# A change to a kernel

A Trainium2 kernel in Tile for eight cores. Each change is traced through the code before it is run; then its result is given, and at the end why.

## The inputs

From the reference program:

~~~python
D_MODEL = 1024
BATCH = 1
SEQ = 1024
DEPTH = 1
HEAD_DIM = 64
N_Q_HEADS = 8
N_KV_HEADS = 2
Q_PER_KV = N_Q_HEADS // N_KV_HEADS
ATTN_WIDTH = N_Q_HEADS * HEAD_DIM
KV_WIDTH = N_KV_HEADS * HEAD_DIM
WINDOW = 128
BLOCK = 128
N_BUCKETS = 32
MAX_DISTANCE = 128
SSM_HEAD_DIM = 64
SSM_HEADS = 8
SSM_GROUPS = 2
HEADS_PER_GROUP = SSM_HEADS // SSM_GROUPS
SSM_WIDTH = SSM_HEADS * SSM_HEAD_DIM
D_STATE = 128
CONV_K = 4
CHUNK = 128
XBC_WIDTH = SSM_WIDTH + 2 * SSM_GROUPS * D_STATE
MIX_WIDTH = ATTN_WIDTH + SSM_WIDTH
IN_WIDTH = ATTN_WIDTH + 2 * KV_WIDTH + SSM_WIDTH + XBC_WIDTH + SSM_HEADS
D_FF = -(-8 * D_MODEL // (3 * 256)) * 256
EPS = 1e-6
kernel_name = "hymba_swa_sink_ssd_adaln_block"
_first_inputs = setup_float32
_narrow_inputs = setup_float32
~~~

The reference program's inputs, by name, type and shape, before any split over the cores:

~~~text
x: bfloat16 [1, 1024, 1024]
c: bfloat16 [1, 1024]
ada_w: bfloat16 [1, 1024, 6144]
ada_b: bfloat16 [1, 6144]
norm1: bfloat16 [1, 1024]
w_in: bfloat16 [1, 1024, 2312]
conv_w: bfloat16 [1, 4, 1024]
conv_b: bfloat16 [1, 1024]
dt_bias: bfloat16 [1, 8]
A_log: bfloat16 [1, 8]
D_skip: bfloat16 [1, 8]
sinks: bfloat16 [1, 8]
attn_out_norm: bfloat16 [1, 512]
ssm_out_norm: bfloat16 [1, 512]
w_o: bfloat16 [1, 1024, 1024]
norm2: bfloat16 [1, 1024]
w_gate_up: bfloat16 [1, 1024, 5632]
w_down: bfloat16 [1, 2816, 1024]
rel_bias: bfloat16 [32, 8]
final_norm: bfloat16 [1024]
~~~

## The kernel

This version passes the check below. Parts that the changes do not touch are left out, as marked.

~~~python
from contextlib import ExitStack
import ml_dtypes
import numpy as np
from concourse import bass, mybir
from concourse.libnrt import (
    TRN2_NUM_CORES_PER_NODE as NODE,
    PhysicalAddress,
    get_dma_mask_from_physical,
    logical_to_physical_core_id,
)
I32 = mybir.dt.int32
BF, F16, F32 = mybir.dt.bfloat16, mybir.dt.float16, mybir.dt.float32
F = mybir.ActivationFunctionType
A = mybir.AluOpType
AX = mybir.AxisListType.X
EPS = 1e-6
NEG = -1.0e30
ALL8 = ("core_a", "core_b", "hbm")
def input_shard_spec():
    return {
        "c": (None, ALL8),
        "ada_w": (None, ALL8, None),
# ... lines 23 to 31 left out
def _bucket(dist):
    n = np.maximum(dist, 0)
    large = 16 + (np.log(np.maximum(n, 1) / 16) / np.log(128 / 16) * 16).astype(np.int32)
    return np.where(n < 16, n, np.minimum(large, 31)).astype(np.int32)
def _consts():
    bf = ml_dtypes.bfloat16
    mats = np.zeros((128, 512), np.float32)
    i = np.arange(128)
    mats[:, 0:128] = np.eye(128)
    mats[:, 128:256] = i[:, None] <= i[None, :]
    mats[i, 256 + 127 - i] = 1.0
    mats[:, 384:512] = i[:, None] > i[None, :]
    onehot = np.zeros((33, 384), np.float32)
    j = np.arange(384)
# ... lines 46 to 51 left out
    for r in range(8):
        p = r // 2
        row = np.zeros(16, np.float32)
        row[0] = NEG if p == 0 else 0.0
        row[1] = 0.0 if p == 0 else 1.0
        for q in range(3):
            row[2 + q] = 1.0 if q < p else 0.0
            row[5 + q] = 0.0 if q < p else 1.0
        row[8 + 2 * p] = row[9 + 2 * p] = 1.0
        flags[r] = row
    return mats.astype(bf), onehot.astype(bf), flags
def _phys(lg, n4):
    return logical_to_physical_core_id(lg, n4, trn_type="TRN2")
# ... lines 65 to 70 left out
        def route(rank, base=base, n4=n4, me=me):
            to = _phys(base + rank, n4)
            pa = PhysicalAddress.from_phys(to)
            return dict(pid=pa.pnc, routing_id=pa.rid, dma_engine_mask=get_dma_mask_from_physical(me, to))
        def incoming(rank, base=base, n4=n4, me=me):
            return bin(get_dma_mask_from_physical(_phys(base + rank, n4), me)).count("1")
        yield r, route, incoming
def kernel(tc, ins, outs):
    nc = tc.nc
    V, S, G, T = nc.vector, nc.scalar, nc.gpsimd, nc.tensor
    mats_np, oh_np, flags_np = _consts()
    mats_d = nc.inline_tensor(mats_np, name="mats_const")
    oh_d = nc.inline_tensor(oh_np, name="onehot_const")
    flags_d = nc.inline_tensor(flags_np, name="flags_const")
    out = outs[0]
    ins = {k: v[:] for k, v in ins.items()}
    EXPLN, TANH = "natural_log_exp_and_others", "exp_and_others"
    ET = mybir.EngineType
    es = ExitStack()
    with es:
        cp = es.enter_context(tc.sbuf_pool(name="cp", bufs=1))
        wk = es.enter_context(tc.sbuf_pool(name="wk", bufs=2))
        pp = es.enter_context(tc.psum_pool(name="pp", bufs=8))
        dp = es.enter_context(tc.tile_pool(name="dp", bufs=1, space=bass.MemoryType.DRAM))
        def ps(shape, dt=F32, name="ps"):
            return pp.tile(shape, dt, name=name, tag="b")
        def ct(shape, dt, name, tag=None):
            return cp.tile(shape, dt, name=name, tag=tag or name)
        def after(a, *bs):
            for b in bs:
                tc.add_manual_dep(
                    a.ins,
                    b.ins.name,
                    mybir.DependencyInfo(mybir.DependencyClass.Sync, mybir.DependencyReason.DATA),
                    reason="order",
                )
# ... lines 107 to 125 left out
        c_in = ct([128, 1], BF, "c_in")
        mats = ct([128, 512], BF, "mats")
        row = lambda ap, n: ap.rearrange("o (r f) -> (o r) f", r=n)
        nc.scalar.dma_start(out=c_in[:], in_=ins["c"].rearrange("o (p f) -> p (o f)", f=1))
        nc.scalar.dma_start(out=ada[:, 1024:2048], in_=ins["ada_w"][0, :, 1024:2048])
        queue = [nc.sync.dma_start(out=ada[:, 0:1024], in_=ins["ada_w"][0, :, 0:1024])]
        S.preload_act_table_set(EXPLN)
        relb = ct([33, 4], BF, "relb")
        V.memset(relb[:], 1.0)
        oh = ct([33, 384], BF, "oh")
        nc.scalar.dma_start(out=oh[:], in_=oh_d[:, :])
        nc.scalar.dma_start(out=relb[0:32, :], in_=ins["rel_bias"])
        def ld(dst, src, depth=2, gate=None):
            d = nc.sync.dma_start(out=dst, in_=src)
            if len(queue) >= depth:
                after(d, queue[-depth])
            if gate is not None:
                after(d, gate)
            queue.append(d)
        pid = nc.sync.partition_id()
        par = pid % 2
        p0 = pid // 2
        prA = ct([56, 128], BF, "prA")
        G.dma_start(out=prA[48:56, :], in_=row(ins["norm1"], 8))
        gpar = nc.gpsimd.partition_id() % 2
        vpar = nc.vector.partition_id() % 2
        xt = ct([128, 3, 1024], BF, "xt")
        ld(xt[:, 1, :], ins["x"][0, bass.ds(p0 * 256, 128), :], 8)
        ld(xt[:, 2, :], ins["x"][0, bass.ds(p0 * 256 + 128, 128), :], 8)
        ld(xt[:, 0, :], ins["x"][0, bass.ds((p0 * 256 + 896) % 1024, 128), :], 8)
        ld(mats[:, 0:128], mats_d[:, 0:128], 8)
        nc.sync.dma_start(out=prA[0:48, :], in_=row(ins["ada_b"], 48))
        prB = ct([20, 128], BF, "prB")
        cwx = ins["conv_w"][0, :, bass.ds(gpar * 256, 256)].rearrange("k (u f) -> k u f", u=2)
        G.dma_start(out=prB[0:8, :], in_=cwx)
        cwb = ins["conv_w"][0].rearrange("k (s f) -> k s f", f=256)[:, 2:4, bass.ds(gpar * 128, 128)]
        G.dma_start(out=prB[8:16, :], in_=cwb)
        cbx = ins["conv_b"][0, bass.ds(gpar * 256, 256)].rearrange("(u f) -> u f", u=2)
        cbb = ins["conv_b"][0].rearrange("(s f) -> s f", f=256)[2:4, bass.ds(gpar * 128, 128)]
        G.dma_start(out=prB[16:18, :], in_=cbx)
        G.dma_start(out=prB[18:20, :], in_=cbb)
        ident = mats[:, 0:128]
        triu = mats[:, 128:256]
        anti = mats[:, 256:384]
        slow = mats[:, 384:512]
        kz = ct([128, 2, 384], F16, "kz")
        V.memset(kz[:], 0.0)
        eps = ct([128, 1], F32, "eps")
        V.memset(eps[:], EPS)
        ones1 = ct([1, 128], BF, "ones1")
        V.memset(ones1[:], 1.0)
        ones16 = ct([128, 256], F16, "ones16")
        V.memset(ones16[:], 1.0)
        nhalf = ct([128, 4], F32, "nhalf")
        G.memset(nhalf[:], -0.5)
        onesf = ct([128, 128], F32, "onesf")
        V.memset(onesf[:], 1.0)
        def rstd(dst, ms):
            n = ms.shape[-1]
            l = wk.tile([128, 4], F32, name="lnr")
            S.activation(l[:, 0:n], ms, F.Ln, bias=eps[:])
            S.activation(dst, l[:, 0:n], F.Exp, scale=-0.5)
        def rsq(dst, ms):
            G.tensor_tensor(dst, ms, nhalf[:, 0 : ms.shape[-1]], A.pow)
        def sum_eps(dst, src, wgt, scale=1.0):
            j_ = wk.tile([128, 256], BF, name="sj")
            V.tensor_tensor_reduce(j_[:, 0 : src.shape[-1]], src, wgt, scale, EPS, A.mult, A.add, dst)
        ce = ct([128, 1], F32, "ce")
        cond = ct([128, 1], F16, "cond")
        S.activation(ce[:], c_in[:], F.Exp, scale=-1.0)
        hrow = ct([1, 16], BF, "hrow")
        hnames = ("dt_bias", "A_log", "D_skip", "sinks")
        for n in range(2):
            nc.scalar.dma_start(out=hrow[:, 4 * n : 4 * n + 4], in_=ins[hnames[n]])
        V.tensor_scalar(ce[:], ce[:], 1.0, None, A.add)
        V.reciprocal(ce[:], ce[:])
        V.tensor_tensor(cond[:], ce[:], c_in[:], A.mult)
        kzf = kz[:].rearrange("p e f -> p (e f)")
        def warm(*ns):
            p_ = ps([128, 512], name="warm")
            for n in ns:
                T.matmul(p_[:, 0:n], kzf[:, 0:128], kzf[:, 0:n], start=True, stop=True)
        warm(512, 512, 512)
        pm = ps([128, 16], name="pm")
        for j in range(16):
            T.matmul(pm[:, j : j + 1], ada[:, j * 128 : j * 128 + 128], cond[:], start=True, stop=True)
        pf = ps([4, 384], name="pf")
        T.matmul(pf[:], relb[:], oh[:], start=True, stop=True)
        warm(512, 512, 512, 512)
        prC = ct([12, 128], BF, "prC")
        m1 = ct([128, 16], F32, "m1")
        m1_ready = V.tensor_copy(m1[:], pm[:])
        s_ = sem()
        n1 = cc.remote_dma_broadcast_einops(ag1[:], m1[:], remote_sem=s_, repeat="R p f -> S p R f")
        cc.wait_inc(s_, n1, acquire=[ag1[:]])
        fb = ct([4, 384], BF, "fb")
        fdr = dp.tile([4, 384], BF, name="fdr")
        sq = ct([128, 1024], BF, "sq")
        sqv = ct([128, 1024], BF, "sqv", "diag")
        ss = ct([128, 4], F32, "ss")
        rs = ct([128, 3], F32, "rs")
        def square_v(dst, src, acc):
            V.tensor_tensor_reduce(dst, src, src, 1.0 / 1024, 0.0, A.mult, A.add, acc)
        square_v(sqv[:], xt[:, 2, :], ss[:, 2:3])
        V.tensor_copy(fb[:], pf[:])
        G.dma_start(out=fdr[:], in_=fb[:])
        id16 = ct([128, 128], F16, "id16")
        G.tensor_copy(id16[:], ident)
        bias = ct([128, 4, 256], BF, "bias")
        fd = fdr[:]
        win_ap = bass.AP(tensor=fd.tensor, offset=fd.offset + 1, ap=[[1, 128], [384, 4], [1, 256]])
        win = ins["w_in"][0].rearrange("(k p) c -> p k c", p=128)
        wx = ct([128, 8, 512], BF, "wx")
        wq = ct([128, 8, 384], BF, "wq")
        wv = ct([128, 8, 64], BF, "wv")
        wz = ct([128, 8, 260], BF, "wz")
        ld(wx[:, :, 0:256], win[:, :, bass.ds(par * 256 + 1280, 256)], 8, gate=m1_ready)
        flags = ct([128, 16], F32, "flags")
        nc.sync.dma_start(out=flags[:], in_=flags_d[bass.ds(pid, 1), :, :].rearrange("o p f -> (o p) f"))
        ld(wz[:, :, 256:260], win[:, :, bass.ds(par * 4 + 2304, 4)], 8)
        ld(wx[:, :, 256:384], win[:, :, bass.ds(par * 128 + 1792, 128)], 8)
        for n in range(2, 4):
            nc.sync.dma_start(out=hrow[:, 4 * n : 4 * n + 4], in_=ins[hnames[n]])
        ld(mats[:, 128:512], mats_d[:, 128:512], 4)
        ld(wq[:, :, 0:256], win[:, :, bass.ds(par * 256, 256)], 4)
        ld(wq[:, :, 256:320], win[:, :, bass.ds(par * 64 + 512, 64)], 4)
        ld(bias[:], win_ap, 4)
        ld(wx[:, :, 384:512], win[:, :, bass.ds(par * 128 + 2048, 128)], 3)
        ld(ada[:, 2048:4096], ins["ada_w"][0, :, 2048:4096], 3)
        ld(wv[:], win[:, :, bass.ds(par * 64 + 640, 64)], 3)
        ld(wz[:, :, 0:256], win[:, :, bass.ds(par * 256 + 768, 256)], 3)
        wo = ct([128, 4, 1024], BF, "wo")
        wov = ins["w_o"][0]
        def load_mid(gate):
            ld(ada[:, 4096:6144], ins["ada_w"][0, :, 4096:6144], 3, gate=gate)
            nc.sync.dma_start(out=prC[0:2, :], in_=row(ins["attn_out_norm"], 2))
            nc.sync.dma_start(out=prC[2:4, :], in_=row(ins["ssm_out_norm"], 2))
            nc.sync.dma_start(out=prC[4:12, :], in_=row(ins["norm2"], 8))
            wo_parts = [(wo[:, f, :], wov[bass.ds(par * 256 + o, 128), :]) for f, o in ((1, 128), (0, 0), (3, 640), (2, 512))]
            late_loads.extend(wo_parts[0:2])
            load_wg0()
            for part in wo_parts[:1:-1]:
                ld(*part, 4)
        wgu_in = ins["w_gate_up"][0].rearrange("(k p) c -> p k c", p=128)
        wg = ct([128, 8, 1408], BF, "wg")
        wu = ct([128, 8, 1408], BF, "wu")
        wdv = ins["w_down"][0].rearrange("(t p) d -> p t d", p=128)
        fnb = ct([128, 1024], BF, "fnb")
        fn_ap = ins["final_norm"]
        late_loads = []
        for o, n in ((0, 256), (256, 256), (512, 512), (1024, 384)):
            c_ = slice(o, o + n)
            for ks in ((slice(0, 6), slice(6, 8)) if o == 256 else (slice(0, 8),)):
                late_loads.append((wg[:, ks, c_], wgu_in[:, ks, bass.ds(par * 1408 + o, n)]))
            late_loads.append((wu[:, :, c_], wgu_in[:, :, bass.ds(par * 1408 + 2816 + o, n)]))
        wg0 = late_loads.pop(0)
        load_wg0 = lambda: ld(*wg0, 4)
        late_loads.reverse()
        def load_more(n, gate=None, depth=2):
            for _ in range(min(n, len(late_loads))):
                dst, src = late_loads.pop()
                ld(dst, src, depth, gate=gate)
                gate = None
        ptp = ps([128, 56], BF, "ptp")
        T.transpose(ptp[:], prA[:], mats[0:56, 0:56])
        ptb = ps([128, 20], BF, "ptb")
        T.transpose(ptb[:], prB[:], mats[0:20, 0:20])
        warm(512, 512, 256)
        S.activation(sq[:], xt[:, 1, :], F.Square, scale=1.0 / 32, accum_out=ss[:, 1:2])
        S.activation(sq[:], xt[:, 0, :], F.Square, scale=1.0 / 32, accum_out=ss[:, 0:1])
        pc = ct([128, 56], F32, "pc")
        V.tensor_copy(pc[:], ptp[:])
        pcb = ct([128, 20], F32, "pcb")
        V.tensor_copy(pcb[:], ptb[:])
        diag = ct([128, 20, 128], BF, "diag")
        def taps(u, e=V):
            for k in range(5):
                c_ = 16 + u if k == 4 else 2 * k + u if u < 2 else 6 + 2 * k + u
                e.tensor_scalar(diag[:, 4 * k + u, :], ident, pcb[:, c_ : c_ + 1], 0.5, A.mult, A.mult)
        mod = ct([128, 48], F32, "mod")
        a1 = ct([128, 8], F32, "a1")
        V.tensor_reduce(mod[:, 0:16], ag1[:].rearrange("p r j -> p j r"), AX, A.add)
        V.tensor_tensor(mod[:, 0:16], mod[:, 0:16], pc[:, 0:16], A.add)
        rstd(rs[:], ss[:, 0:3])
        dgx = ct([128, 3, 128], F16, "dgx")
        for t in (1, 2):
            V.tensor_scalar(dgx[:, t, :], ident, rs[:, t : t + 1], None, A.mult)
        S.activation(dgx[:, 0, :], ident, F.Copy, scale=rs[:, 0:1])
        V.scalar_tensor_tensor(a1[:], mod[:, 8:16], 1.0, pc[:, 48:56], A.add, A.mult)
        triuf = ct([128, 128], F32, "triuf")
        taps(0, G)
        taps(1, G)
        G.tensor_copy(triuf[:], triu)
        taps(2, G)
        hT = ct([128, 8, 384], F16, "hT")
        pxt = []
        for k in range(8):
            p_ = ps([128, 384], name="pxt")
            for t in (1, 2, 0):
                o = t * 128
                T.matmul(p_[:, o : o + 128], xt[:, t, k * 128 : k * 128 + 128], dgx[:, t, :], start=True, stop=True)
            pxt.append(p_)
        for k in range(8):
            if k % 2 == 0:
                V.tensor_scalar(hT[:, k, :], pxt[k][:], a1[:, k : k + 1], mod[:, k : k + 1], A.mult, A.add)
            else:
                S.activation(hT[:, k, :], pxt[k][:], F.Identity, bias=mod[:, k : k + 1], scale=a1[:, k : k + 1])
        def b2(ap):
            return ap.unsqueeze(1).to_broadcast([128, 2, 4])
        def jr(ap):
            return ap.rearrange("p (j r) -> p j r", r=4)
        def b64(ap, n=4):
            return ap.unsqueeze(2).to_broadcast([128, n, 64])
        def hv(ap):
            return ap.rearrange("p (r d) -> p r d", d=64)
# ... lines 341 to 343 left out
        def kproj_mm(k0, k1, a=0, b=256):
            if k0 == 0:
                pk[a] = ps([128, 256], name="pk")[:, 0 : b - a]
            for k in range(k0, k1):
                T.matmul(pk[a], wq[:, k, 256:384], hT[:, k, a:b], start=k == 0, stop=k == 7)
        def kproj_out(a=0, b=256):
            S.activation(kz[0:64, 0, a:b], pk[a][0:64, :], F.Copy)
            S.activation(kz[64:128, 1, a:b], pk[a][64:128, :], F.Copy)
        def qproj(j, us=(0, 1)):
            pq = at[j].setdefault("pq", {})
            for u in us:
                pq[u] = ps([128, 128], name="pq")
                for k in range(8):
                    T.matmul(
                        pq[u][:],
                        wq[:, k, u * 128 : u * 128 + 128],
                        hT[:, k, 128 + j * 128 : 256 + j * 128],
                        start=k == 0,
                        stop=k == 7,
                    )
        def qproj_out(j):
            pq = at[j]["pq"]
            for u in range(2):
                S.activation(qT[:, u, j * 128 : j * 128 + 128], pq[u][:], F.Copy, scale=0.125)
        bias0 = ct([128, 4, 256], BF, "bias0")
        sb = ct([128, 4, 256], F32, "sb")
        xbT = ct([128, 4, 264], F16, "xbT")
        px = {}
        def x_mm(u, k, a=0, b=259):
            T.matmul(px[u][:, a:b], wx[:, k, u * 128 : u * 128 + 128], hT[:, k, 125 + a : 125 + b], start=k == 0, stop=k == 7)
        def x_out(u, a=0, b=259, e=V):
            if a == 0:
                V.tensor_scalar(xbT[:, u, 0:3], px[u][:, 0:3], flags[:, 1:2], None, A.mult)
                a = 3
            if e is S:
                S.activation(xbT[:, u, a:b], px[u][:, a:b], F.Copy)
            else:
                V.tensor_copy(xbT[:, u, a:b], px[u][:, a:b])
        ya = ct([128, 2, 256], F16, "ya")
        ssA = ct([128, 2], F32, "ssA")
        def scores(j):
            a = at[j]
            a["nm"] = wk.tile([128, 4], F32, name="nm")
            a["esk"] = wk.tile([128, 4], F32, name="esk")
            a["rsum"] = wk.tile([128, 4], F32, name="rsum")
# ... lines 389 to 401 left out
        def rowmax_u(j, u, es=(0, 1)):
            a = at[j]
            for e in es:
                h = 2 * u + e
                b_ = (bias0, bias)[j][:, h, ::-1]
                V.tensor_tensor_reduce(
                    sb[:, h, :], a["s"][u][:, e, :], b_, -1.0, nsnk[:, h : h + 1], A.add, A.min, a["nm"][:, h : h + 1]
                )
        def rowmax_fin(j, u):
            a = at[j]
            h = slice(2 * u, 2 * u + 2)
            V.tensor_tensor(a["esk"][:, h], snk[:, h], a["nm"][:, h], A.add)
        def probs_u(j, u):
            rowmax_u(j, u)
            rowmax_fin(j, u)
            probs(j, 2 * u, 2 * u + 2)
        def probs(j, h0=0, h1=4):
            a = at[j]
            if h0 == 0:
                a["P"] = wk.tile([128, 4, 256], F16, name="Pm", tag="a")
            for h in range(h0, h1):
                S.activation(
                    a["P"][:, h, :],
                    sb[:, h, :],
                    F.Exp,
                    scale=-1.0,
                    bias=a["nm"][:, h : h + 1],
                    accum_out=a["rsum"][:, h : h + 1],
                )
            if h1 == 4:
                S.activation(a["esk"][:], a["esk"][:], F.Exp)
        def ptrans_u(j, u):
            a = at[j]
            p_ = ps([128, 4, 128], F16, "ppt")
            a["ppt", u] = p_
            for e in range(2):
                for s_ in range(2):
                    T.transpose(p_[:, 2 * e + s_, :], a["P"][:, 2 * u + e, s_ * 128 : s_ * 128 + 128], id16[:])
        def ptcopy_u(j, u):
            a = at[j]
            if u == 0:
                a["PT"] = wk.tile([128, 8, 128], F16, name="PT", tag="b")
                V.tensor_copy(a["PT"][:, 0:4, :], a["ppt", 0][:])
            else:
                S.activation(a["PT"][:, 4:8, :], a["ppt", 1][:], F.Copy)
        def ptrans(j):
            ptrans_u(j, 0)
            ptrans_u(j, 1)
        def denom(j):
            a = at[j]
            V.tensor_tensor(a["rsum"][:], a["rsum"][:], a["esk"][:], A.add)
            V.reciprocal(a["rsum"][:], a["rsum"][:])
        def ptcopy(j):
            ptcopy_u(j, 0)
            ptcopy_u(j, 1)
            denom(j)
        def pvalue(j):
            a = at[j]
            po = ps([128, 4, 64], name="po")
            for h in range(4):
                for s_ in range(2):
                    T.matmul(po[:, h, :], a["PT"][:, 2 * h + s_, :], vt[:, j + s_, :], start=s_ == 0, stop=s_ == 1)
            V.tensor_tensor(hv(ya[:, j, :]), po[:], b64(a["rsum"][:]), A.mult)
            sj = wk.tile([128, 256], BF, name="sj")
            at[j]["ss_ready"] = S.activation(sj[:], ya[:, j, :], F.Square, scale=512 ** -0.5, accum_out=ssA[:, j : j + 1])
            s_ = sem()
            n_ = cc.remote_dma_broadcast_einops(agA[:, j, :], ssA[:, j : j + 1], remote_sem=s_, repeat="R p f -> S p (R f)")
            cc.wait_inc(s_, n_, acquire=[agA[:, j, :]])
        ltd = ct([128, 2, 2, 4, 128], BF, "ltd")
        def decay_ops(j, ns, e=S):
            for n in ns:
                hl, r = n // 4, n % 4
                d = (dtA, dlo)[hl]
                sc = d[:, 4 * j + r : 4 * j + r + 1]
                if e is S:
                    S.activation(ltd[:, j, hl, r, :], triu, F.Copy, scale=sc)
                else:
                    e.tensor_scalar(ltd[:, j, hl, r, :], triu, sc, None, A.mult)
        xcT = ct([128, 4, 256], BF, "xcT")
        cv = {}
        def conv_mm(u, a=0, b=256):
            pcv = ps([128, 256], name="pcv")[:, 0 : b - a]
            cv[u] = pcv
            T.matmul(pcv, diag[:, 16 + u, :], ones16[:, a:b], start=True, stop=False)
            for k in (3, 2, 1, 0):
                T.matmul(pcv, diag[:, 4 * k + u, :], xbT[:, u, a + k : b + k], start=False, stop=k == 0)
        def conv_act(u, a=0, b=256):
            conv_act_s(u, a, b)
            conv_act_v(u, a, b)
        cth = {}
        def conv_act_s(u, a, b):
            cth[u] = wk.tile([128, 256], F32, name="th", tag="c")
            S.activation(cth[u][:, a:b], cv[u], F.Tanh)
        def conv_act_v(u, a, b):
            V.scalar_tensor_tensor(xcT[:, u, a:b], cth[u][:, a:b], 1.0, cv[u], A.add, A.mult)
        def mod2_send():
            pm2 = ps([128, 32], name="pm2")
            for j in range(32):
                at[0]["pm2"] = T.matmul(pm2[:, j : j + 1], ada[:, 2048 + j * 128 : 2176 + j * 128], cond[:], start=True, stop=True)
            m2 = ct([128, 32], F32, "m2")
            at[0]["m2"] = S.activation(m2[:], pm2[:], F.Copy)
            s_ = sem()
            n2 = cc.remote_dma_broadcast_einops(ag2[:], m2[:], remote_sem=s_, repeat="R p f -> S p R f")
            cc.wait_inc(s_, n2, acquire=[ag2[:]])
        g16 = ct([128, 32], F16, "g16")
        red = ct([128, 2, 32], F32, "red")
        def mod2_recv():
            V.tensor_reduce(red[:, 0, :], ag2[:].rearrange("p r j -> p j r"), AX, A.add)
            G.tensor_tensor(mod[:, 16:48], red[:, 0, :], pc[:, 16:48], A.add)
            G.tensor_copy(g16[:, 0:8], mod[:, 16:24])
        def mod2_rest():
            G.tensor_copy(g16[:, 24:32], mod[:, 24:32])
            G.tensor_scalar(red[:, 1, 0:8], mod[:, 32:40], 1.0, None, A.add)
            G.tensor_tensor(g16[:, 16:24], red[:, 1, 0:8], pcn[:, 4:12], A.mult)
            G.tensor_scalar(g16[:, 8:16], mod[:, 40:48], 0.5, None, A.mult)
        rows24 = ct([24, 128], F16, "rows24")
        gdr = dp.tile([8, 128], F16, name="gdr")
        def param_rows():
            pg = ps([24, 128], F16, name="psh")
            T.transpose(pg[:], g16[:, 8:32], id16[:])
            S.activation(rows24[:], pg[:], F.Copy)
        def load_gb1():
            nc.sync.dma_start(out=gdr[:], in_=rows24[0:8, :])
            gd = gdr[:]
            ld(gb[:, 1], bass.AP(tensor=gd.tensor, offset=gd.offset, ap=[[0, 128], [1, 1024]]))
        def spread_h(n, hf, dst, later=False):
            pg = ps([128, 512], name="pg")
            for j in range(4):
# ... lines 530 to 537 left out
            def copy():
                S.activation(dst[:, hf * 512 : hf * 512 + 512], pg[:], F.Copy)
# ... lines 540 to 547 left out
        def zproj(j, pz=None, ks=range(8)):
            if pz is None:
                pz = ps([128, 256], name="pz")
            for k in ks:
                T.matmul(pz[:, 0:256], hT[:, k, 128 + j * 128 : 256 + j * 128], wz[:, k, 0:256], start=k == 0, stop=k == 7)
            return pz
        def zsilu(j, src):
            zsilu_s(j, src)
            zsilu_v(j, src)
        def zsilu_s(j, src):
            at[j]["zth"] = wk.tile([128, 256], F16, name="zth")
            S.activation(at[j]["zth"][:], src, F.Tanh, scale=0.5)
        def zsilu_v(j, src):
            th = at[j]["zth"]
            V.scalar_tensor_tensor(zs[:, j, :], th[:], 1.0, src, A.add, A.mult)
        mid = ct([128, 3, 1024], BF, "mid", "wd")
        W = mid[:, 0].rearrange("p (j r f) -> p j r f", j=2, r=4)
        mst = mid[:, 1:3].rearrange("p j f -> p (j f)")[:, 0:1536].rearrange("p (j q f) -> p j q f", j=2, q=3)
        def ssd_mats_mm(j):
            pb = ps([128, 4, 128], name="pb")
            for hl in range(2):
                T.matmul(
                    pb[:].rearrange("p r f -> p (r f)"),
                    slow,
                    ltd[:, j, hl].rearrange("p r f -> p (r f)"),
                    start=hl == 0,
                    stop=hl == 1,
                )
            return pb
        def ssd_mats_exp(j, pb):
            L = wk.tile([128, 4, 128], BF, name="L", tag="b")
            S.activation(L[:], pb[:], F.Exp)
            at[j]["L"] = L
        def ssd_mats(j):
            ssd_mats_exp(j, ssd_mats_mm(j))
        def ssd_cb(j):
            cs = slice(j * 128, j * 128 + 128)
            pcb_ = ps([128, 128], name="pcb")
            T.matmul(pcb_[:], xcT[:, 2, cs], xcT[:, 3, cs], start=True, stop=True)
            at[j]["cb"] = pcb_
        def ssd_cbm(j):
            cbm = wk.tile([128, 128], BF, name="cbm")
            at[j]["cbm"] = cbm
            V.tensor_tensor(cbm[:], at[j]["cb"][:], triu, A.mult)
        def ssd_w(j):
            cbm = at[j]["cbm"]
            V.tensor_tensor(W[:, j], at[j]["L"][:], cbm[:].unsqueeze(1).to_broadcast([128, 4, 128]), A.mult)
        def ssd_y(j):
            py = ps([128, 256], name="py")
            for r in range(4):
                o = slice(r * 64, r * 64 + 64)
                T.matmul(py[:, o], W[:, j, r, :], xdt[:, j, o], start=True, stop=False)
                T.matmul(py[:, o], dI[:, r, :], xr[:, j, o], start=False, stop=True)
            at[j]["py"] = py
# ... lines 602 to 605 left out
        def carry_weights():
            G.tensor_tensor(De[:], agDq[:, 0:3, bass.ds(gpar, 1), :].rearrange("p q g f -> p q (g f)"), fl4(2), A.mult)
            G.tensor_tensor(De[:], De[:], fl4(5), A.add)
            G.tensor_copy(wts[:, 0], fl4(2))
            G.tensor_tensor(wts[:, 0, 1, :], wts[:, 0, 1, :], De[:, 2, :], A.mult)
            G.tensor_tensor(De[:, 1, :], De[:, 1, :], De[:, 2, :], A.mult)
            G.tensor_tensor(wts[:, 0, 0, :], wts[:, 0, 0, :], De[:, 1, :], A.mult)
            G.tensor_tensor(wts[:, 1], wts[:, 0], cd[:, 0, :].unsqueeze(1).to_broadcast([128, 3, 4]), A.mult)
        yT = ct([128, 2, 4, 128], BF, "yT")
        agTq = agT[:].rearrange("p (q g) f -> p q g f", g=2)
        def carry(j, e=V):
            m_ = mst[:, j].rearrange("p q (r d) -> p q r d", d=64)
            src = agTq[:, 0:3, bass.ds(vpar if e is V else gpar, 1), :].rearrange("p q g (r d) -> p q (g r) d", d=64)
            e.tensor_tensor(m_, src, wts[:, j].unsqueeze(3).to_broadcast([128, 3, 4, 64]), A.mult)
        def state_out(j, terms=range(4)):
            cs = slice(j * 128, j * 128 + 128)
            if 0 in terms:
                at[j]["pyo"] = ps([128, 256], name="pyo")
            pyo = at[j]["pyo"]
            for n in terms:
                if n < 3:
                    T.matmul(pyo[:], xcT[:, 3, cs], mst[:, j, n, :], start=n == 0, stop=n == 2 and j == 0)
                elif j:
                    T.matmul(pyo[:], xcT[:, 3, cs], S0[:], start=False, stop=True)
        def mix_pre(j):
            yc = wk.tile([128, 256], F32, name="yc", tag="c")
            at[j]["yc"] = yc
            V.tensor_tensor(hv(yc[:]), hv(at[j]["pyo"][:]), b64(ecd[:, 4 * j : 4 * j + 4]), A.mult)
        def mix_gate(j):
            yg = wk.tile([128, 256], BF, name="yg")
            at[j]["yg"] = yg
            V.tensor_tensor(yg[:], at[j]["py"][:], at[j]["yc"][:], A.add)
            V.tensor_tensor(yg[:], yg[:], zs[:, j, :], A.mult)
        def attn_stat(j):
            ra = wk.tile([128, 1], F32, name="ra")
            at[j]["ra"] = ra
            sum_eps(ra[:], agA[:, j, :], flags[:, 8:16])
            rsq(ra[:], ra[:])
        def attn_dg(j):
            ra = at[j]["ra"]
            dg = wk.tile([128, 128], F16, name="dg")
            V.tensor_scalar(dg[:], id16[:], ra[:], None, A.mult)
            at[j]["dg"] = dg
        def mix_norm(j, between=None):
            yg = at[j]["yg"]
            rr = wk.tile([128, 1], F32, name="rr")
            sum_eps(rr[:], yg[:], yg[:], 1.0 / 1024)
            rsq(rr[:], rr[:])
            if between is not None:
                between()
            yn = wk.tile([128, 256], F16, name="yns")
            V.tensor_scalar(yn[:], yg[:], rr[:], None, A.mult)
            at[j]["yn"] = yn
        def mix_stat(j):
            yg = at[j]["yg"]
            rab = wk.tile([128, 2], F32, name="rab")
            at[j]["rab"] = rab
            sum_eps(rab[:, 1:2], yg[:], yg[:], 1.0 / 1024)
            sum_eps(rab[:, 0:1], agA[:, j, :], flags[:, 8:16])
            rsq(rab[:], rab[:])
        def mix_apply(j):
            yg, rab = at[j]["yg"], at[j]["rab"]
            yn = wk.tile([128, 256], F16, name="yns")
            V.tensor_scalar(yn[:], yg[:], rab[:, 1:2], None, A.mult)
            at[j]["yn"] = yn
            dg = wk.tile([128, 128], F16, name="dg")
            V.tensor_scalar(dg[:], id16[:], rab[:, 0:1], None, A.mult)
            at[j]["dg"] = dg
        def mix_alloc(j):
            at[j]["pt"] = ps([128, 2, 128], F16, "pty"), ps([128, 2, 128], name="pty")
        def mix_t(j):
            yn, dg = at[j]["yn"], at[j]["dg"]
            pt, pt2 = at[j]["pt"]
            for u in range(2):
                T.transpose(pt[:, u, :], yn[:, u * 128 : u * 128 + 128], id16[:])
            for u in range(2):
                T.matmul(pt2[:, u, :], ya[:, j, u * 128 : u * 128 + 128], dg[:], start=True, stop=True)
            for u in range(2):
                V.tensor_scalar(yT[:, j, 2 + u, :], pt[:, u, :], pcn[:, 2 + u : 3 + u], None, A.mult)
            for u in range(2):
                S.activation(yT[:, j, u, :], pt2[:, u, :], F.Copy, scale=pcn[:, u : u + 1])
        tx_ready, pw_done = {}, {}
        PARTS = [[(0, 512), (512, 768), (768, 1024)], [(0, 512), (512, 1024)]]
        def w_out_part(j, n):
            lo, hi = PARTS[j][n]
            p_ = ps([128, 512], name="pw")
            v = p_[:, 0 : hi - lo]
            for f in (2, 3, 0, 1):
                mm = T.matmul(v, yT[:, j, f, :], wo[:, f, lo:hi], start=f == 2, stop=f == 1)
            pw_done[j, n] = mm
            tx_ready[j, n] = V.tensor_tensor(tx[j][:, lo:hi], v, gb[:, 0, lo:hi], A.mult)
            return p_
        def swap(dst, src, cuts):
            ss_ = [sem() for _ in cuts]
            for r, route, incoming in _arms(tc, [ET.Pool]):
                to = route(r ^ 1)
                for s_, (a, b) in zip(ss_, cuts):
                    cc.remote_dma(dst[:, a:b], src[:, a:b], remote_sem=s_, **to)
            for s_, (a, b) in zip(ss_, cuts):
                cc.wait_inc(s_, 16, acquire=[dst[:, a:b]], expected_ns=2000)
        x1 = xt[:, 0:2]
        xs = {0: xt[:, 0], 1: xt[:, 2]}
        h2T = ct([128, 8, 256], F16, "h2T", "wq")
        fin = [{}, {}]
        HALVES = [(0, 512), (512, 1024)]
        CUTS = [(0, 256), (256, 512), (512, 896), (896, 1024)]
        def add_own(dst, a, b, lo, hi, e=V):
            e.tensor_tensor(dst[:, lo:hi], a[:, lo:hi], b[:, lo:hi], A.add)
        def shift_start(j):
            fin[j]["pt"] = []
            for hf in range(2):
                pt = ps([128, 4, 128], name="pth")
                if j == 0 and hf:
                    pick = ident[0:24, 20:24].unsqueeze(2).to_broadcast([24, 4, 128])
                    T.matmul(pt[:], rows24[:], pick, start=True, stop=False)
                fin[j]["pt"].append(pt)
        hs = [slice(0, 512), slice(512, 1024)]
        def ffn_in(j, between=None):
            s2 = wk.tile([128, 3], F32, name="s2")
            x1a = wk.tile([128, 1024], BF, name="x1a", tag="a")
            fin[j]["x1a"] = x1a
            r1 = wk.tile([128, 1], F32, name="r1f")
            fin[j]["r1"] = r1
            n_ = 3
            sqs = [[(0, 512)], [(512, 640)], [(640, 1024)]] if j == 0 else [[(0, 512)], [(512, 640), (640, 1024)]]
            m = 0
            for (lo, hi), parts in zip(PARTS[j], sqs):
                V.tensor_tensor(x1[:, j, lo:hi], xs[j][:, lo:hi], rx[:, j, lo:hi], A.add)
                for a, b in parts:
                    acc = s2[:, m : m + 1]
                    m += 1
                    if m < 3:
                        S.activation(sq[:, a:b], x1[:, j, a:b], F.Square, scale=1.0 / 32, accum_out=acc)
                    else:
                        square_v(sq[:, a:b], x1[:, j, a:b], acc)
            if between is not None:
                between()
            if j == 0:
                conv_act_v(3, 128, 256)
            sum_eps(r1[:], s2[:, 0:n_], onesf[:, 0:n_])
            for h_ in hs:
                V.tensor_tensor(x1a[:, h_], x1[:, j, h_], a2b[:, h_], A.mult)
            rsq(r1[:], r1[:])
        def ffn_dg(j):
            dg = wk.tile([128, 128], F16, name="dg")
            V.tensor_scalar(dg[:], id16[:], fin[j]["r1"][:], None, A.mult)
            fin[j]["dg"] = dg
        def ffn_in2(j):
            dg, x1a = fin[j]["dg"], fin[j]["x1a"]
            rows = slice(j * 128, j * 128 + 128)
            for hf in range(2):
                pt = fin[j]["pt"][hf]
                for k_ in range(4):
                    c_ = slice((hf * 4 + k_) * 128, (hf * 4 + k_) * 128 + 128)
                    own = j == 1 or hf == 0
                    T.matmul(pt[:, k_, :], x1a[:, c_], dg[:], start=own, stop=own or k_ == 3)
                if not hf:
                    for k_ in (0, 2):
                        sh = mod[:, 24 + k_ : 26 + k_].unsqueeze(2).to_broadcast([128, 2, 128])
                        V.tensor_tensor(h2T[:, k_ : k_ + 2, rows], pt[:, k_ : k_ + 2, :], sh, A.add)
                elif j:
                    for k_ in range(4):
                        S.activation(h2T[:, 4 + k_, rows], pt[:, k_, :], F.Identity, bias=mod[:, 28 + k_ : 29 + k_])
                else:
                    for k_ in (0, 2):
                        S.activation(h2T[:, 4 + k_ : 6 + k_, rows], pt[:, k_ : k_ + 2, :], F.Copy)
        up = {}
        def up_mm(j, i0, between=None):
            rows = slice(j * 128, j * 128 + 128)
            pgu = ps([128, 2, 2, 128], name="pgu")
            up[j, i0] = pgu
            n = min(2, 11 - i0)
            for w_, wt in ((0, wg), (1, wu)):
                if w_ and between is not None:
                    between()
                for i in range(n):
                    for k in (0, 1, 4, 5, 2, 3, 6, 7):
# ... lines 783 to 789 left out
        def up_act(j, i0):
            rows = slice(j * 128, j * 128 + 128)
            n = min(2, 11 - i0)
            pgu = up[j, i0]
            sg = wk.tile([128, 2, 128], F32, name="sg", tag="c")
            S.activation(sg[:, 0:n, :], pgu[:, 0, 0:n, :], F.Tanh, scale=0.5)
            V.scalar_tensor_tensor(sg[:, 0:n, :], sg[:, 0:n, :], 1.0, pgu[:, 0, 0:n, :], A.add, A.mult)
            V.tensor_tensor(actT[:, i0 : i0 + n, rows], sg[:, 0:n, :], pgu[:, 1, 0:n, :], A.mult)
        def ffn_up(j, i0):
            up_mm(j, i0)
            up_act(j, i0)
        pdn = {}
        def ffn_down_mm(j, a, b):
            p_ = ps([128, 512], name="pd")
            pdn[a] = p_
            for f in range(11):
                T.matmul(p_[:, 0 : b - a], actT[:, f, j * 128 : j * 128 + 128], wd[:, f, a:b], start=f == 0, stop=f == 10)
        def ffn_down_out(j, a, b):
            V.tensor_tensor(td[:, j, a:b], pdn[a][:, 0 : b - a], gb[:, 1, a:b], A.mult)
        def ffn_down(j, a, b):
            ffn_down_mm(j, a, b)
            ffn_down_out(j, a, b)
        def down0_mm(f0, f1):
            for f in range(f0, f1):
                for hf in range(2):
                    T.matmul(down0[hf][:], actT[:, f, 0:128], wd[:, f, hs[hf]], start=f == 0, stop=f == 10)
        def down0_out():
            for hf in range(2):
                V.tensor_tensor(td[:, 0, hs[hf]], down0[hf][:], gb[:, 1, hs[hf]], A.mult)
        def final_start(j, cuts):
            fin[j]["s2"] = wk.tile([128, 4], F32, name="s2")
            fin[j]["xf"] = wk.tile([128, 1024], BF, name="xf", tag="a")
        def final_sum(j, cuts, n):
            a, b = cuts[n]
            V.tensor_tensor(x1[:, j, a:b], x1[:, j, a:b], rx2[:, j, a:b], A.add)
            acc = fin[j]["s2"][:, n : n + 1]
            if b - a < 256:
                square_v(sq[:, a:b], x1[:, j, a:b], acc)
            else:
                S.activation(sq[:, a:b], x1[:, j, a:b], F.Square, scale=1.0 / 32, accum_out=acc)
        def final_scale(j, cuts, n):
            a, b = cuts[n]
            V.tensor_tensor(fin[j]["xf"][:, a:b], x1[:, j, a:b], fnb[:, a:b], A.mult)
        def final(j, cuts, between=None):
            n = len(cuts)
            r1 = wk.tile([128, 1], F32, name="r1f")
            sum_eps(r1[:], fin[j]["s2"][:, 0:n], onesf[:, 0:n])
            if between is not None:
                between()
            rsq(r1[:], r1[:])
            for n_, o in enumerate((vpar * 512, 512 - vpar * 512)):
                V.tensor_scalar(yo[:, j, n_, :], fin[j]["xf"][:, bass.ds(o, 512)], r1[:], None, A.mult)
        ov = out[0].rearrange("(p t q) d -> t q p d", p=4, t=2, q=128)
        def gather(j):
            ss_ = [sem() for _ in range(3)]
            for r, route, incoming in _arms(tc, [ET.Pool, ET.SP]):
                p_, g_ = r // 2, r % 2
                if p_:
                    dst = gath[:, j, p_ - 1, g_ * 512 : g_ * 512 + 512]
                    cc.remote_dma(dst, yo[:, j, 0, :], remote_sem=ss_[p_ - 1], **route(0))
                if r == 0:
                    nc.sync.dma_start(out=ov[j, :, 0], in_=yo[:, j].rearrange("p h f -> p (h f)"))
                    for q, s_ in enumerate(ss_):
                        n_ = incoming(2 * q + 2) + incoming(2 * q + 3)
                        cc.wait_inc(s_, n_, acquire=[gath[:, j, q]])
                        nc.sync.dma_start(out=ov[j, :, q + 1], in_=gath[:, j, q])
        pdt = ps([128, 8], name="pdt")
        for u in range(2):
            px[u] = ps([128, 259], name="px")
        def dt_mm(k):
            for j in range(2):
                T.matmul(
                    pdt[:, 4 * j : 4 * j + 4],
                    hT[:, k, 128 + j * 128 : 256 + j * 128],
                    wz[:, k, 256:260],
                    start=k == 0 and j == 0,
                    stop=k == 7 and j == 1,
                )
# ... lines 868 to 880 left out
        ea = ct([128, 4], F32, "ea")
        S.activation(ea[:], alg, F.Exp)
        px[2] = ps([128, 259], name="px")
        for k in range(8):
            x_mm(2, k)
        dtr = ct([128, 8], F32, "dtr")
        V.tensor_tensor(jr(dtr[:]), jr(pdt[:]), b2(dtb), A.add)
        ax = ct([128, 8], F32, "ax")
        V.scalar_tensor_tensor(ax[:], dtr[:], -1.0, dtr[:], A.mult, A.max)
        S.activation(ax[:], ax[:], F.Exp, scale=-1.0)
        x_out(0)
        S.activation(ax[:], ax[:], F.Ln, bias=1.0)
        S.preload_act_table_set(TANH)
        x_out(1)
        dt_ = ct([128, 8], F32, "dt_")
        V.scalar_tensor_tensor(dt_[:], dtr[:], 0.0, ax[:], A.max, A.add)
        dtA = ct([128, 8], F32, "dtA")
        V.scalar_tensor_tensor(jr(dtA[:]), jr(dt_[:]), -1.0, b2(ea[:]), A.mult, A.mult)
        conv_mm(0)
        pa = ps([128, 16], name="pa")
        T.matmul(pa[:, 0:8], triuf[:], dtA[:], start=True, stop=True)
        T.matmul(pa[:, 8:16], onesf[:], dtA[:], start=True, stop=True)
        x_out(2)
        acs = ct([128, 16], F32, "acs")
        V.tensor_copy(acs[:], pa[:])
        dec = ct([128, 12], F32, "dec")
        V.tensor_tensor(dec[:, 4:12], acs[:, 8:16], acs[:, 0:8], A.subtract)
        V.tensor_tensor(dec[:, 0:4], dec[:, 4:8], acs[:, 12:16], A.add)
        conv_mm(1)
        ecd = ct([128, 16], F32, "ecd")
        S.activation(ecd[:], acs[:], F.Exp)
        cd = jr(ecd[:, 8:16])
        conv_act(0)
# ... lines 914 to 917 left out
        cc.wait_inc(s_, nD, acquire=[agD[:]])
        S.activation(dec[:], dec[:], F.Exp)
        V.tensor_copy(wq[:, :, 320:384], wq[:, :, 256:320])
        conv_mm(2)
# ... lines 922 to 927 left out
        for r in range(4):
            S.activation(dI[:, r, :], ident, F.Copy, scale=dsk[:, r : r + 1])
        dbf = ct([128, 8], BF, "dbf")
        dlo = ct([128, 8], F32, "dlo")
        V.tensor_copy(dbf[:], dtA[:])
        V.tensor_tensor(dlo[:], dtA[:], dbf[:], A.subtract)
        G.tensor_copy(bias0[:, :, 0:128], bias[:, :, 0:128])
        taps(3, G)
        decay_ops(0, (0, 1, 2, 3), G)
        ptx = ps([128, 2, 256], BF, "ptx")
        def ptx_t(u):
            for j in range(2):
                T.transpose(ptx[:, j, u * 128 : u * 128 + 128], xcT[:, u, j * 128 : j * 128 + 128], ident)
# ... lines 941 to 968 left out
        V.tensor_scalar(nsnk[:], snk, -1.0, None, A.mult)
        V.tensor_scalar(bias0[:, :, 128:256], bias[:, :, 128:256], flags[:, 0:1], None, A.add)
        decay_ops(0, (4, 5), S)
        decay_ops(0, (6, 7), V)
# ... lines 973 to 982 left out
        W = mid[:, 0].rearrange("p (j r f) -> p j r f", j=2, r=4)
# ... lines 984 to 986 left out
        def vproj(t0, t1):
            pv = ps([128, 3, 64], name="pv")[:, t0:t1, :]
            for t in range(t0, t1):
                for k in range(8):
                    T.matmul(pv[:, t - t0, :], hT[:, k, t * 128 : t * 128 + 128], wv[:, k, :], start=k == 0, stop=k == 7)
            return pv
# ... lines 993 to 1022 left out
        pn = ps([128, 12], BF, "pn")
        T.transpose(pn[:], prC[:], mats[0:12, 0:12])
        pcn = ct([128, 12], F32, "pcn")
        load_more(4, at[0]["pm2"], 4)
# ... lines 1027 to 1061 left out
        load_more(99, pw_done[0, 2], 8)
        add_own(xs[0], xt[:, 1], tx[0], *PARTS[0][2], G)
        for lo, hi in PARTS[0][0:2]:
            add_own(xs[0], xt[:, 1], tx[0], lo, hi)
        h2T = ct([128, 8, 256], F16, "h2T", "wq")
        actT = ct([128, 11, 256], BF, "actT", "hT")
        def copies():
            zsilu_s(1, pz1[:])
        S0 = ct([128, 256], BF, "S0")
        def s0():
            pS = ps([128, 256], name="pS")
            T.matmul(pS[:], Br[:, 0, :], xdec[:, 2, :], start=True, stop=True)
            S.activation(S0[:], pS[:], F.Copy)
            copies()
# ... lines 1076 to 1096 left out
        wd = ct([128, 11, 1024], BF, "wd")
        def load_wd(f, n, gate=None):
            ld(wd[:, f : f + n, :], wdv[:, f : f + n, :], gate=gate)
        ptrans(1)
        ptcopy(1)
# ... lines 1102 to 1124 left out
        load_gb1()
        ld(fnb[:], bass.AP(tensor=fn_ap.tensor, offset=fn_ap.offset, ap=[[0, 128], [1, 1024]]))
        swap(rx[:, 1], tx[1], PARTS[1])
        for lo, hi in HALVES:
            add_own(xs[1], xt[:, 2], tx[1], lo, hi)
        down0 = [ps([128, 512], name="pd") for _ in range(2)]
        down0_mm(0, 9)
        ffn_in(1)
        shift_start(1)
        ffn_dg(1)
        ffn_in2(1)
        down0_mm(9, 11)
        down0_out()
        swap(rx2[:, 0], td[:, 0], HALVES)
        ffn_up(1, 0)
        for lo, hi in HALVES:
            add_own(x1[:, 0], x1[:, 0], td[:, 0], lo, hi)
        ffn_up(1, 2)
        final_start(0, HALVES)
        final_sum(0, HALVES, 0)
        final_sum(0, HALVES, 1)
        final_scale(0, HALVES, 0)
        final_scale(0, HALVES, 1)
        ffn_up(1, 4)
        final(0, HALVES)
        gather(0)
        for i0 in (6, 8, 10):
            ffn_up(1, i0)
        final_start(1, CUTS)
        ffn_down(1, *CUTS[0])
        ffn_down(1, *CUTS[1])
        swap(rx2[:, 1], td[:, 1], CUTS[0:2])
        for n in range(2):
            add_own(x1[:, 1], x1[:, 1], td[:, 1], *CUTS[n])
        ffn_down_mm(1, *CUTS[2])
        for n in range(2):
            final_sum(1, CUTS, n)
        final_scale(1, [(0, 512)], 0)
        ffn_down_out(1, *CUTS[2])
        add_own(x1[:, 1], x1[:, 1], td[:, 1], *CUTS[2])
        ffn_down(1, *CUTS[3])
        swap(rx2[:, 1], td[:, 1], CUTS[2:4])
        add_own(x1[:, 1], x1[:, 1], td[:, 1], *CUTS[3])
        final_sum(1, CUTS, 2)
        final_sum(1, CUTS, 3)
        final(1, CUTS, lambda: [final_scale(1, CUTS, n) for n in (2, 3)])
        gather(1)
~~~

## The check

Each version is built for the chip and then run in the instruction-level simulator with its race detector on. The run must end, and the outputs must be finite and agree with the reference within bounds. A version can fail by a data race, a semaphore race, a deadlock, NaN or inf, wrong values, a read of memory that it has not written, or a refusal by the build. The simulator fills memory that was never written with NaN and refuses most reads of bytes that still belong to an earlier tile. Tile gives a tile its slot at its first write; tiles of one tag take their slots in the order in which the code first writes them, while other ready work may be reordered; a deadlock over slots is found when the kernel is built. The race detector takes semaphore waits and drains, with what follows from them, as order. Queue order serves between TensorE's matmuls and transposes, except in the row-tile case below; on another engine it does not order a compute instruction's write after an earlier compute instruction's read, whatever the distance. It also counts as data races, when nothing orders them, two engines on one PSUM bank and 32-partition quadrant, reads included; two matmuls from different row tiles of one tiling mode into one bank and quadrant; and two Pool instructions in which different Q7 cores both read or both write the same 16 partitions, the cores being counted from each operand's start partition. A wait on an engine's compute instruction covers its earlier compute instructions. Most reads of SBUF or PSUM bytes last written under another tensor's name are refused, padding included.

## Change 1, to the kernel above

~~~diff
--- before.py
+++ after.py
@@ -153,17 +153,6 @@
         ld(xt[:, 1, :], ins["x"][0, bass.ds(p0 * 256, 128), :], 8)
         ld(xt[:, 2, :], ins["x"][0, bass.ds(p0 * 256 + 128, 128), :], 8)
         ld(xt[:, 0, :], ins["x"][0, bass.ds((p0 * 256 + 896) % 1024, 128), :], 8)
-        ld(mats[:, 0:128], mats_d[:, 0:128], 8)
-        nc.sync.dma_start(out=prA[0:48, :], in_=row(ins["ada_b"], 48))
-        prB = ct([20, 128], BF, "prB")
-        cwx = ins["conv_w"][0, :, bass.ds(gpar * 256, 256)].rearrange("k (u f) -> k u f", u=2)
-        G.dma_start(out=prB[0:8, :], in_=cwx)
-        cwb = ins["conv_w"][0].rearrange("k (s f) -> k s f", f=256)[:, 2:4, bass.ds(gpar * 128, 128)]
-        G.dma_start(out=prB[8:16, :], in_=cwb)
-        cbx = ins["conv_b"][0, bass.ds(gpar * 256, 256)].rearrange("(u f) -> u f", u=2)
-        cbb = ins["conv_b"][0].rearrange("(s f) -> s f", f=256)[2:4, bass.ds(gpar * 128, 128)]
-        G.dma_start(out=prB[16:18, :], in_=cbx)
-        G.dma_start(out=prB[18:20, :], in_=cbb)
         ident = mats[:, 0:128]
         triu = mats[:, 128:256]
         anti = mats[:, 256:384]
@@ -224,16 +213,24 @@
         sqv = ct([128, 1024], BF, "sqv", "diag")
         ss = ct([128, 4], F32, "ss")
         rs = ct([128, 3], F32, "rs")
-        def square_v(dst, src, acc):
-            V.tensor_tensor_reduce(dst, src, src, 1.0 / 1024, 0.0, A.mult, A.add, acc)
+        def square_v(dst, src, acc, init=0.0):
+            V.tensor_tensor_reduce(dst, src, src, 1.0 / 1024, init, A.mult, A.add, acc)
         square_v(sqv[:], xt[:, 2, :], ss[:, 2:3])
-        V.tensor_copy(fb[:], pf[:])
-        G.dma_start(out=fdr[:], in_=fb[:])
+        square_v(sqv[:, 0:384], xt[:, 0, 640:1024], ss[:, 3:4], EPS)
         id16 = ct([128, 128], F16, "id16")
         G.tensor_copy(id16[:], ident)
         bias = ct([128, 4, 256], BF, "bias")
         fd = fdr[:]
         win_ap = bass.AP(tensor=fd.tensor, offset=fd.offset + 1, ap=[[1, 128], [384, 4], [1, 256]])
+        ld(mats[:, 0:128], mats_d[:, 0:128], 8, gate=m1_ready)
+        nc.sync.dma_start(out=prA[0:48, :], in_=row(ins["ada_b"], 48))
+        prB = ct([20, 128], BF, "prB")
+        cwx = ins["conv_w"][0, :, bass.ds(par * 256, 256)].rearrange("k (u f) -> k u f", u=2)
+        cwb = ins["conv_w"][0].rearrange("k (s f) -> k s f", f=256)[:, 2:4, bass.ds(par * 128, 128)]
+        cbx = ins["conv_b"][0, bass.ds(par * 256, 256)].rearrange("(u f) -> u f", u=2)
+        cbb = ins["conv_b"][0].rearrange("(s f) -> s f", f=256)[2:4, bass.ds(par * 128, 128)]
+        for lo, hi, src in ((0, 8, cwx), (8, 16, cwb), (16, 18, cbx), (18, 20, cbb)):
+            nc.sync.dma_start(out=prB[lo:hi, :], in_=src)
         win = ins["w_in"][0].rearrange("(k p) c -> p k c", p=128)
         wx = ct([128, 8, 512], BF, "wx")
         wq = ct([128, 8, 384], BF, "wq")
@@ -292,11 +289,9 @@
         T.transpose(ptb[:], prB[:], mats[0:20, 0:20])
         warm(512, 512, 256)
         S.activation(sq[:], xt[:, 1, :], F.Square, scale=1.0 / 32, accum_out=ss[:, 1:2])
-        S.activation(sq[:], xt[:, 0, :], F.Square, scale=1.0 / 32, accum_out=ss[:, 0:1])
+        S.activation(sq[:, 0:640], xt[:, 0, 0:640], F.Square, scale=1.0 / 32, accum_out=ss[:, 0:1])
         pc = ct([128, 56], F32, "pc")
         V.tensor_copy(pc[:], ptp[:])
-        pcb = ct([128, 20], F32, "pcb")
-        V.tensor_copy(pcb[:], ptb[:])
         diag = ct([128, 20, 128], BF, "diag")
         def taps(u, e=V):
             for k in range(5):
@@ -306,12 +301,19 @@
         a1 = ct([128, 8], F32, "a1")
         V.tensor_reduce(mod[:, 0:16], ag1[:].rearrange("p r j -> p j r"), AX, A.add)
         V.tensor_tensor(mod[:, 0:16], mod[:, 0:16], pc[:, 0:16], A.add)
-        rstd(rs[:], ss[:, 0:3])
+        lnr = ct([128, 3], F32, "lnr")
+        S.activation(lnr[:, 1:3], ss[:, 1:3], F.Ln, bias=eps[:])
+        S.activation(lnr[:, 0:1], ss[:, 0:1], F.Ln, bias=ss[:, 3:4])
+        S.activation(rs[:], lnr[:], F.Exp, scale=-0.5)
         dgx = ct([128, 3, 128], F16, "dgx")
         for t in (1, 2):
             V.tensor_scalar(dgx[:, t, :], ident, rs[:, t : t + 1], None, A.mult)
         S.activation(dgx[:, 0, :], ident, F.Copy, scale=rs[:, 0:1])
         V.scalar_tensor_tensor(a1[:], mod[:, 8:16], 1.0, pc[:, 48:56], A.add, A.mult)
+        pcb = ct([128, 20], F32, "pcb")
+        V.tensor_copy(pcb[:], ptb[:])
+        V.tensor_copy(fb[:], pf[:])
+        G.dma_start(out=fdr[:], in_=fb[:])
         triuf = ct([128, 128], F32, "triuf")
         taps(0, G)
         taps(1, G)
@@ -819,12 +821,12 @@
         def final_start(j, cuts):
             fin[j]["s2"] = wk.tile([128, 4], F32, name="s2")
             fin[j]["xf"] = wk.tile([128, 1024], BF, name="xf", tag="a")
-        def final_sum(j, cuts, n):
+        def final_sum(j, cuts, n, init=0.0):
             a, b = cuts[n]
             V.tensor_tensor(x1[:, j, a:b], x1[:, j, a:b], rx2[:, j, a:b], A.add)
             acc = fin[j]["s2"][:, n : n + 1]
             if b - a < 256:
-                square_v(sq[:, a:b], x1[:, j, a:b], acc)
+                square_v(sq[:, a:b], x1[:, j, a:b], acc, init)
             else:
                 S.activation(sq[:, a:b], x1[:, j, a:b], F.Square, scale=1.0 / 32, accum_out=acc)
         def final_scale(j, cuts, n):
@@ -833,10 +835,14 @@
         def final(j, cuts, between=None):
             n = len(cuts)
             r1 = wk.tile([128, 1], F32, name="r1f")
-            sum_eps(r1[:], fin[j]["s2"][:, 0:n], onesf[:, 0:n])
-            if between is not None:
+            if j:
+                s2 = fin[j]["s2"]
+                S.activation(r1[:], s2[:, 2:3], F.Ln, bias=s2[:, 3:4])
+                S.activation(r1[:], r1[:], F.Exp, scale=-0.5)
                 between()
-            rsq(r1[:], r1[:])
+            else:
+                sum_eps(r1[:], fin[j]["s2"][:, 0:n], onesf[:, 0:n])
+                rsq(r1[:], r1[:])
             for n_, o in enumerate((vpar * 512, 512 - vpar * 512)):
                 V.tensor_scalar(yo[:, j, n_, :], fin[j]["xf"][:, bass.ds(o, 512)], r1[:], None, A.mult)
         ov = out[0].rearrange("(p t q) d -> t q p d", p=4, t=2, q=128)
@@ -1150,6 +1156,7 @@
         gather(0)
         for i0 in (6, 8, 10):
             ffn_up(1, i0)
+        S.preload_act_table_set(EXPLN)
         final_start(1, CUTS)
         ffn_down(1, *CUTS[0])
         ffn_down(1, *CUTS[1])
@@ -1165,7 +1172,9 @@
         ffn_down(1, *CUTS[3])
         swap(rx2[:, 1], td[:, 1], CUTS[2:4])
         add_own(x1[:, 1], x1[:, 1], td[:, 1], *CUTS[3])
+        s01 = wk.tile([128, 1], F32, name="ra")
+        sum_eps(s01[:], fin[1]["s2"][:, 0:2], onesf[:, 0:2])
         final_sum(1, CUTS, 2)
-        final_sum(1, CUTS, 3)
+        final_sum(1, CUTS, 3, s01[:])
         final(1, CUTS, lambda: [final_scale(1, CUTS, n) for n in (2, 3)])
         gather(1)
~~~

### Trace

1. The hunks in order.
- Hunk 1 removes the load of `mats[:, 0:128]`, the `prA[0:48]` load, and the `prB` tile with its four Pool-queue loads. They stood just before `ident = mats[:, 0:128]`.
- Hunk 2 gives `square_v` an `init`. It adds a square over `xt[:, 0, 640:1024]` into `ss[:, 3:4]` and removes the `fb` copy and the `fdr` DMA. After `win_ap` it puts the `mats[:, 0:128]`, `prA` and `prB` loads, now all on the sync queue with `par`, and the first is gated by `m1_ready`.
- Hunk 3 narrows the ScalarE square of `xt[:, 0]` to 0:640 and removes the `pcb` copy.
- Hunk 4 replaces `rstd(rs...)` by `lnr` and three activations. After `a1` it puts the `pcb` copy, the `fb` copy and `G.dma_start(out=fdr[:], in_=fb[:])`.
- Hunk 5 gives `final_sum` an `init`.
- Hunk 6 splits `final`: j = 1 uses Ln and Exp, j = 0 the old path.
- Hunk 7 preloads EXPLN after the last `ffn_up`.
- Hunk 8 adds `s01` (pool `wk`, tag `ra`) and passes it as `init`.

2. Who writes `mats[:, 0:128]`, and who reads it first? `mats = ct([128, 512], BF, "mats")` creates it in `cp` with one buffer. After hunk 1 its first write in code order is `ld(mats[:, 0:128], mats_d[:, 0:128], 8, gate=m1_ready)`, below `win_ap`. The other load, `ld(mats[:, 128:512], ...)`, comes later still and covers other columns.
Readers: `ident = mats[:, 0:128]` only builds a view. The `warm` calls multiply `kzf`, the `pm` matmuls read `ada` and `cond`, and `pf` reads `relb` and `oh`. None of these touches `mats`.
Then comes `G.tensor_copy(id16[:], ident)`. It is unchanged, sits below the two `square_v` lines, and is five lines above the new load. So it is a read of 128 columns × 2 bytes = 256 bytes per partition with no earlier write.

3. Could the copy be reordered behind the load? Dependencies come from the order in which the code accesses a tile. The copy is traced first, so the load that follows is a write after that read, and it must wait for the copy. Reordering of ready work keeps that edge. The `gate=m1_ready` edge delays the load further and does not turn the pair round. No other line writes `id16`, and `id16` feeds `T.transpose(..., id16[:])` and every `dg`. The suspicion stands: `id16` is taken from bytes that nothing has written.

4. The same question for `fdr`. `fd = fdr[:]`, and `win_ap` is a raw pattern over `fd.tensor` with offset 1, rows `[1, 128]`, `[384, 4]`, `[1, 256]`. For p = 0, h = 0 it reads elements 1..256; for p = 127, h = 3 it ends at 1 + 127 + 1152 + 255 = 1535, the last of 4 × 384 = 1536. The bounds hold.
The reader is `ld(bias[:], win_ap, 4)`, between the `wq[:, :, 256:320]` load and the `wx[:, :, 384:512]` load. It is unchanged. The writer was above it. Now `G.dma_start(out=fdr[:], in_=fb[:])` follows `a1`, well below the `ptp` transposes. Again the only write comes after the read in code order. `bias` would take unwritten DRAM, and both `bias0` and the attention scores read it. This is a second fault of the same kind.

5. PSUM slots: does holding `pf` and `ptb` longer close a cycle? The pool has eight slots under tag `b`. `pf` is now released by `V.tensor_copy(fb[:], pf[:])` and `ptb` by the `pcb` copy. Both stand before the loop that writes the eight `pxt` tiles. The copies need only `pf` and `ptb`, while the VectorE lines before them need `ag1`, `pc` and `rs`. None waits for a `pxt` tile, so there is no cycle here.

6. `prB` and `prA`. The slices (0,8), (8,16), (16,18), (18,20) cover all 20 rows before `T.transpose(ptb[:], prB[:], mats[0:20, 0:20])`. `par` is `nc.sync.partition_id() % 2`, and the DMAs are on `nc.sync`, so the register belongs to the issuing engine. `prA[0:48]` and `prA[48:56]` are both written before `ptp`. For these later readers, `mats[0:56, 0:56]` is loaded in time.

7. The norm arithmetic. `ss[:, 3:4]` gets EPS + Σ over 384 columns / 1024. `ss[:, 0:1]` gets Σ over 640 columns with (1/32)² = 1/1024. Ln with `bias=ss[:, 3:4]` gives ln(mean + EPS) for tile 0. Tiles 1 and 2 use `bias=eps[:]`. All three columns of `lnr` are written before the Exp, so `rs` is right. The second write of `sqv` is on the same engine under the same tile, and `diag` takes that tag's slot later, after both.

8. The tail. CUTS[3] is 128 wide, so `final_sum(1, CUTS, 3, s01[:])` takes `square_v`; CUTS[2] is 384 wide and goes to ScalarE. `s01` holds s2[0] + s2[1] + EPS, both columns having been written by the earlier `final_sum` calls. `s2[:, 3]` then holds that plus its own share, and Ln of `s2[:, 2]` with that bias gives the full mean plus EPS. `s01` is a `[128, 1]` fp32 operand, which the Trainium skill's page on DVE scalar operands allows as a pointer scalar. Tag `ra` has two slots whose earlier tiles were last read in `attn_dg`, if those are used at all; the calls are in left-out lines.

9. ACT tables. Ln and Exp share `natural_log_exp_and_others`, according to the Trainium skill's page on activation LUTs. `S.preload_act_table_set(EXPLN)` follows the last Tanh of `ffn_up(1, 10)` in code order, and later ScalarE work before the Ln is Square. By the Trainium skill's page, the back end loads a needed set in any case. No wrong value is met here.

10. Weighing. Steps 2 and 4 give two reads with no earlier write, on every schedule, because the dependency runs from the read to the late write. The copy into `id16` is first in code order and can run early; the `bias` load follows. NaN would appear downstream, but the unwritten read comes before it. A refusal or a stall at build, if the missing first write upsets slot placement, is possible and less likely on the printed lines. The forecast is a read of never-written memory, first at `G.tensor_copy(id16[:], ident)`.

Verdict before the run: it reads memory that it has not written, or goes out of bounds (chance of passing: 3 in 100).

### Result

The version read memory that it had not written, or went out of bounds.

~~~text
concourse.bass_interp.WorkerFailure: Worker process crashed during simulation: 1 (exit code 1), 3 (exit code 1), 4 (exit code 1)
Worker 1 raised RuntimeError: Attempt to read data for sbuf tensor mats_120 (id: 16) accessed memory that's uninitialized
(The other workers' errors are in this exception's `raised`, and on stderr.)
~~~

## Trying a fix

Steps 2 and 3 found this fault: `mats_120` is `mats`, read by `G.tensor_copy(id16[:], ident)` before its load. The copy must follow that load. Step 4's `fdr` fault is the same slip; moving the `bias` load below the `fdr` write keeps the late `fb` copy.

~~~diff
--- before.py
+++ after.py
@@ -219,9 +219,9 @@
         square_v(sqv[:, 0:384], xt[:, 0, 640:1024], ss[:, 3:4], EPS)
         id16 = ct([128, 128], F16, "id16")
-        G.tensor_copy(id16[:], ident)
         bias = ct([128, 4, 256], BF, "bias")
         fd = fdr[:]
         win_ap = bass.AP(tensor=fd.tensor, offset=fd.offset + 1, ap=[[1, 128], [384, 4], [1, 256]])
         ld(mats[:, 0:128], mats_d[:, 0:128], 8, gate=m1_ready)
+        G.tensor_copy(id16[:], ident)
         nc.sync.dma_start(out=prA[0:48, :], in_=row(ins["ada_b"], 48))
         prB = ct([20, 128], BF, "prB")
@@ -247,5 +247,4 @@
         ld(wq[:, :, 0:256], win[:, :, bass.ds(par * 256, 256)], 4)
         ld(wq[:, :, 256:320], win[:, :, bass.ds(par * 64 + 512, 64)], 4)
-        ld(bias[:], win_ap, 4)
         ld(wx[:, :, 384:512], win[:, :, bass.ds(par * 128 + 2048, 128)], 3)
         ld(ada[:, 2048:4096], ins["ada_w"][0, :, 2048:4096], 3)
@@ -315,4 +314,5 @@
         V.tensor_copy(fb[:], pf[:])
         G.dma_start(out=fdr[:], in_=fb[:])
+        ld(bias[:], win_ap, 4)
         triuf = ct([128, 128], F32, "triuf")
         taps(0, G)
~~~

Both reads now follow their writes in code order, so each waits for its DMA. The printed readers of `bias` stand below the new load. `queue` keeps its length, and each depth still names an earlier load, so no cycle is seen. The remaining risk is a second fault that the first hid: the sync-queue loads of `prB`, or the tail's Ln path with `s01`. Passing is likely. Chance of passing: 85 in 100.

The patched version passed the check.

The run confirms that both early reads are gone and that the late `fb` copy, the `prB` loads and the Ln tail pass together; the patched version was not run on a chip. The patch cures the fault, but no run tested the two moves apart. It gives up the early place of the `bias` load. Another place to mend was the `fdr` write, moved back above that load at the price of the late `fb` copy.

## Why change 1 failed

The deciding rule is the check's: memory must be written before it is read. Tile draws dependencies from the order in which the code accesses a tile, so a load written below a read waits for that read. In the first kernel the ungated load above `ident` protected the copy into `id16`, and the `fdr` write above `ld(bias[:], win_ap, 4)` protected the other read. By the code, a chip would be harmed too: `id16` would hold leftover bytes and feed the transposes and every `dg`.

The trace in hindsight. The forecast was right. Step 2 decided it, and step 3 closed the one escape, reordering. The message confirms the tensor.

One false count, in step 2: "five lines above the new load". The load is the fourth line after `G.tensor_copy(id16[:], ident)`, after `bias`, `fd` and `win_ap`.

The second fault, in step 4, is sound by the code, with 1 + 127 + 1152 + 255 = 1535 recounted, but it had no message of its own. In the patched version `fdr` is written before the `bias` load reads it.

The passing run settles the doubts of steps 5 to 8, the late `fb` and `pcb` copies included. Step 8's slots of tag `ra` rested on left-out calls.

To carry over. When a load or a copy is moved later in a Tile kernel, list every read between its old and new place, including reads through a view such as `ident` or a raw pattern such as `win_ap`. The dependency follows code order, so a read left above its only write gets unwritten bytes on every schedule.
